# A change to a kernel

A Trainium2 kernel in Tile. Each change is traced through the code before it is run; then its result is given, and at the end why.

## The inputs

From the reference program:

~~~python
D_MODEL = 2048
BATCH = 1
SEQ = 256
DEPTH = 2
N_MIXERS = 3
PLE_DIM = 256
FFN_DIM = ((8 * D_MODEL + 3 * 256 - 1) // (3 * 256)) * 256
RMS_EPS = 1e-6
ROPE_THETA = 500000.0
NEG_INF = -1e30
FORCED_SCORE = 1e9
SSD_INNER = 2 * D_MODEL
SSD_HEAD_DIM = 64
SSD_HEADS = SSD_INNER // SSD_HEAD_DIM
SSD_GROUPS = 8
SSD_STATE = 128
SSD_CONV = 4
SSD_CHUNK = 128
SSD_CONV_DIM = SSD_INNER + 2 * SSD_GROUPS * SSD_STATE
SSD_PROJ = SSD_INNER + SSD_CONV_DIM + SSD_HEADS
LRU_WIDTH = D_MODEL
LRU_BLOCK_DIM = 256
LRU_BLOCKS = LRU_WIDTH // LRU_BLOCK_DIM
LRU_CONV = 4
LRU_C = 8.0
NSA_HEAD_DIM = 128
NSA_HEADS = D_MODEL // NSA_HEAD_DIM
NSA_KV_GROUPS = 4
NSA_HPG = NSA_HEADS // NSA_KV_GROUPS
NSA_QDIM = NSA_HEADS * NSA_HEAD_DIM
NSA_KVDIM = NSA_KV_GROUPS * NSA_HEAD_DIM
NSA_PROJ = NSA_QDIM + 6 * NSA_KVDIM + 3 * NSA_HEADS
ROT_DIM = NSA_HEAD_DIM // 4
CMP_LEN = 32
CMP_STRIDE = 16
SEL_LEN = 64
SEL_TOPK = 16
WINDOW = 512
Q_BLOCK = 128
N_NSA = DEPTH // N_MIXERS
~~~

The reference program's inputs, by name, type and shape:

~~~text
x: float32 [1, 256, 2048]
p: float32 [2, 1, 256, 256]
positions: int32 [1, 256]
norm_mix: float32 [2, 2048]
norm_ffn: float32 [2, 2048]
norm_ple: float32 [2, 2048]
w_ple_up: float32 [2, 256, 2048]
w_ple_gate: float32 [2, 2048, 2048]
w_ffn_in: float32 [2, 2048, 11264]
w_ffn_out: float32 [2, 5632, 2048]
norm_final: float32 [2048]
ssd_in_proj: float32 [1, 2048, 10304]
ssd_conv_w: float32 [1, 4, 6144]
ssd_conv_b: float32 [1, 6144]
ssd_dt_bias: float32 [1, 64]
ssd_a_log: float32 [1, 64]
ssd_d: float32 [1, 64]
ssd_norm: float32 [1, 4096]
ssd_out_proj: float32 [1, 4096, 2048]
lru_in_proj: float32 [1, 2048, 4096]
lru_conv_w: float32 [1, 4, 2048]
lru_conv_b: float32 [1, 2048]
lru_wa: float32 [1, 8, 256, 256]
lru_ba: float32 [1, 2048]
lru_wx: float32 [1, 8, 256, 256]
lru_bx: float32 [1, 2048]
lru_a_param: float32 [1, 2048]
lru_out_proj: float32 [1, 2048, 2048]
nsa_in_proj: float32 [0, 2048, 5168]
nsa_cmp_pe: float32 [0, 2, 32, 128]
nsa_cmp_w1: float32 [0, 2, 4096, 128]
nsa_cmp_w2: float32 [0, 2, 128, 128]
nsa_out_proj: float32 [0, 2048, 2048]
~~~

## The kernel

This version passes the check below.

~~~python
from collections import deque
from contextlib import ExitStack
import numpy as np
import concourse.bass as bass
import concourse.tile as tile
from concourse import mybir
from concourse._compat import with_exitstack
from concourse.masks import make_identity
F32 = mybir.dt.float32
F32R = mybir.dt.float32r
I32 = mybir.dt.int32
AF = mybir.ActivationFunctionType
ALU = mybir.AluOpType
P = 128
T = 256
D = 2048
KT = D // P
FFN = 5632
EPS = 1e-6
PW = 512
NB = PW // P
KG = 2
RUN = 16
_VEC = {}
_n = 0
for _name, _w in (
    ("norm_mix", 32), ("norm_ffn", 32), ("norm_ple", 32), ("norm_final", 16),
    ("ssd_cw", 4 * 48), ("ssd_cb", 48), ("ssd_norm", 32), ("ssd_d", 32),
    ("lru_cw", 64), ("lru_cb", 16), ("lru_ba", 16), ("lru_bx", 16), ("lru_ap", 16),
    ("dt_bias", 1), ("a_log", 1),
):
    _VEC[_name] = _n
    _n += _w
NVEC = _n
class Trunk:
    def __init__(self, ctx, tc):
        self.tc, self.nc = tc, tc.nc
        nc = self.nc
        pool = lambda name, bufs, **kw: ctx.enter_context(tc.tile_pool(name=name, bufs=bufs, **kw))
        self.const = pool("const", 1)
        self.act = pool("act", 48)
        self.wraw = pool("wraw", 5)
        self.wsp = pool("wsp", 4)
        self.tmp = pool("tmp", 2)
        self.ssd = pool("ssd", 2)
        self.ps = pool("ps", 8, space=bass.MemoryType.PSUM)
        self.side = deque()
        self.credit = 0.0
        self.last_table = None
        self.post = deque()
        c = self.const
        self.ident = c.tile([P, P], F32, name="ident")
        make_identity(nc, self.ident)
        self.identr = c.tile([P, P], F32R, name="identr")
        nc.vector.tensor_copy(self.identr, self.ident)
        self.sel = c.tile([P, 64], F32R, name="sel")
        nc.vector.tensor_tensor(self.sel, self.ident[:, :64], self.ident[:, 64:], ALU.add)
        self.ones = c.tile([P, P], F32, name="ones")
        nc.vector.memset(self.ones, 1.0)
        warm = c.tile([P, 1], F32, name="warm")
        nc.scalar.activation(warm, self.ones[:, :1], AF.Identity)
        mask = self.act.tile([P, 256], F32, name="mask", tag="a")
        nc.gpsimd.memset(mask, 0.0)
        for o in (0, P):
            nc.gpsimd.affine_select(
                out=mask[:, o:o + P], in_=mask[:, o:o + P],
                compare_op=ALU.is_ge, fill=-1e30, base=0, pattern=[[1, P]], channel_multiplier=-1)
        self.mask = c.tile([P, 256], F32R, name="maskr")
        nc.vector.tensor_copy(self.mask, mask)
        self.vecs = c.tile([P, NVEC], F32, name="vecs")
        self.h = c.tile([P, KT, T], F32, name="h")
    def vec(self, name, i=0):
        o = _VEC[name] + i
        return self.vecs[:, o:o + 1]
    def table(self, out, in_, func, **kw):
        i = self.nc.scalar.activation(out, in_, func, **kw).ins
        if self.last_table is not None:
            self.tc.add_manual_dep(
                i, self.last_table.name,
                mybir.DependencyInfo(mybir.DependencyClass.NoSync, mybir.DependencyReason.DATA),
                reason="table order")
        self.last_table = i
    def bank(self):
        return self.ps.tile([P, 512], F32, name="bank", tag="bank")
    @staticmethod
    def advance(queue):
        while queue:
            try:
                next(queue[0])
                return
            except StopIteration:
                queue.popleft()
    def pump(self, n):
        self.credit = min(self.credit + n, n + 1)
        while self.credit >= 1:
            self.credit -= 1
            self.advance(self.side)
    def drain_post(self):
        while self.post:
            self.advance(self.post)
    def drain_side(self):
        while self.side:
            self.advance(self.side)
    def split(self, src):
        nc = self.nc
        x = self.act.tile([P, 2 * T], F32R, name="x", tag="a")
        nc.scalar.copy(x[:, :T], src)
        nc.vector.tensor_tensor(x[:, T:], src, x[:, :T].bitcast(F32), ALU.subtract)
        return x
    def split_scaled(self, src, w):
        nc = self.nc
        x = self.act.tile([P, 2 * T], F32R, name="x", tag="a")
        nc.scalar.activation(x[:, :T], src, AF.Copy, scale=w)
        nc.vector.scalar_tensor_tensor(x[:, T:], src, w, x[:, :T].bitcast(F32), ALU.mult, ALU.subtract)
        return x
    def total(self, b, t=None):
        nc = self.nc
        s = self.tmp.tile([P, T], F32, name="s", tag="s", bufs=3)
        nc.scalar.copy(s, b[:, T:])
        if t is None:
            t = self.tmp.tile([P, T], F32, name="t", tag="t", bufs=7)
        nc.vector.tensor_tensor(t, b[:, :T], s, ALU.add)
        return t
    def totals(self, banks):
        return [self.total(b) for b in banks]
    def scaled(self, t, r):
        self.nc.vector.tensor_tensor(t, t, r, ALU.mult)
        return t
    def square_add(self, acc, src, first):
        nc = self.nc
        if first:
            nc.scalar.activation(acc, src, AF.Square)
        else:
            q = self.tmp.tile([P, T], F32, name="q", tag="q")
            nc.scalar.activation(q, src, AF.Square)
            nc.vector.tensor_tensor(acc, acc, q, ALU.add)
    def rstd(self, acc, n, out, wait=4, last=False):
        nc = self.nc
        yield
        yield
        b = self.bank()
        for c in range(2):
            for i, a in enumerate(acc):
                nc.tensor.matmul(b[:, c:c + 1], a[:, c * P:(c + 1) * P], self.ones[:, 0:1],
                                 start=c + i == 0, stop=i == len(acc) - 1, skip_group_check=True)
        st = lambda name, dt=F32: self.tmp.tile([P, 2], dt, name=name, tag=name)
        v, t, hv = st("rs_v"), st("rs_t"), st("rs_h")
        nc.vector.tensor_scalar(v, b[:, 0:2], 1.0 / n, EPS, ALU.mult, ALU.add)
        nc.vector.tensor_scalar(hv, v, -0.5, None, ALU.mult)
        y = st("rs_y", I32)
        cur = y.bitcast(F32)
        if last:
            self.table(t, v, AF.Sqrt)
            nc.vector.reciprocal(cur, t)
        else:
            g = st("rs_g", I32)
            nc.vector.tensor_scalar(g, v.bitcast(I32), 1, None, ALU.logical_shift_right)
            nc.vector.tensor_scalar(y, g, -1, 0x5F3759DF, ALU.mult, ALU.add)
        for i in range(1 if last else 3):
            nc.vector.tensor_tensor(t, cur, cur, ALU.mult)
            nc.vector.tensor_tensor(t, t, hv, ALU.mult)
            nxt = st(f"rs_y{i % 2}")
            nc.vector.scalar_tensor_tensor(nxt, t, 1.5, cur, ALU.add, ALU.mult)
            cur = nxt
        dg = self.tmp.tile([P, 2, P], F32, name="dg", tag="dg", bufs=1)
        for c in range(2):
            nc.vector.tensor_scalar(dg[:, c, :], self.ident, cur[:, c:c + 1], None, ALU.mult)
        for _ in range(wait):
            yield
        b2 = self.bank()
        for c in range(2):
            nc.tensor.matmul(b2[:, c * P:(c + 1) * P], self.ones, dg[:, c, :],
                             start=c == 0, stop=True, skip_group_check=True)
        if last:
            out.append(b2[:, :T])
        else:
            r = self.tmp.tile([P, T], F32, name="r", tag="r", bufs=3)
            nc.scalar.copy(r, b2[:, :T])
            out.append(r)
    def weights(self, w, width=PW, kt=KG, also=None):
        nc = self.nc
        raw = self.wraw.tile([P, kt, width], F32, name="raw", tag="raw")
        nc.sync.dma_start(raw, w)
        if also:
            also()
        n = max(1, 1024 // width)
        for k in range(0, kt, n):
            hi = self.wsp.tile([P, n, width], F32R, name="hi", tag="hi")
            lo = self.wsp.tile([P, n, width], F32R, name="lo", tag="lo")
            src = raw[:, k:k + n, :]
            nc.scalar.copy(hi, src)
            nc.vector.tensor_tensor(lo, src, hi.bitcast(F32), ALU.subtract)
            yield [(hi[:, i, :], lo[:, i, :]) for i in range(n)]
    def panel(self, w, xs, pump=1.4, kt=KG, nb=NB, pre=None, post=True, apart=False):
        nc = self.nc
        banks = [self.bank() for _ in range(nb)]
        nk = w.shape[0] * kt
        todo = []
        size = RUN // nb
        count = [0, 0]
        def product(j, k, part, lo):
            b, x, wt = banks[j], xs[k], part[lo][:, j * P:(j + 1) * P]
            if lo:
                nc.tensor.matmul(b[:, T:], wt, x[:, :T], start=False, stop=k == nk - 1, skip_group_check=True)
            else:
                nc.tensor.matmul(b, wt, x, start=k == 0, stop=False, skip_group_check=True)
            count[0] += 1 if lo else 2
            while count[0] >= 3 * nb * (count[1] + 1):
                count[1] += 1
                if post:
                    self.advance(self.post)
                self.pump(pump)
        def group(last):
            if last and apart:
                for j in range(nb):
                    for lo in (0, 1):
                        for k, part in todo:
                            product(j, k, part, lo)
            else:
                for k, part in todo:
                    for j in range(nb):
                        product(j, k, part, 0)
                order = [(j, k, part) for k, part in todo for j in range(nb)]
                if last:
                    order.sort(key=lambda o: o[0])
                for j, k, part in order:
                    product(j, k, part, 1)
            todo.clear()
        k = 0
        for g in range(w.shape[0]):
            for parts in self.weights(w[g], nb * P, kt, pre and (lambda: pre(g))):
                for part in parts:
                    todo.append((k, part))
                    k += 1
                    if len(todo) == size or k == nk:
                        group(k == nk)
        if post:
            self.drain_post()
        return banks
    def norm_block(self, i, norm, layer, square=True):
        hb = self.h[:, i, :]
        if i == 0:
            self.u = []
        if norm != "norm_final":
            self.u.append(self.split_scaled(hb, self.vec(norm, layer * KT + i)))
        if square:
            self.norm_square(i, norm == "norm_final" and i == KT - 1)
        if norm == "norm_final":
            self.nc.scalar.activation(hb, hb, AF.Copy, scale=self.vec(norm, i))
    def norm_square(self, i, apart=False):
        if i == 0 or apart:
            self.acc = [] if i == 0 else self.acc
            self.acc.append(self.tmp.tile([P, T], F32, name="acc", tag="acc"))
        self.square_add(self.acc[-1], self.h[:, i, :], i == 0 or apart)
    def norm_end(self, last=False):
        out, acc = [], self.acc
        yield from self.rstd(acc, D, out, last=last)
        self.r = out[0]
    def add_to_h(self, i, t):
        hb = self.h[:, i, :]
        self.nc.vector.tensor_tensor(hb, hb, t, ALU.add)
    def out_product(self, w, xs, norm, layer, pump=1.25, between=None, panels=range(D // PW)):
        for n in panels:
            if between:
                between(n)
            for j, t in enumerate(self.totals(self.panel(w[n], xs, pump))):
                self.add_to_h(n * NB + j, t)
                if norm:
                    self.norm_block(n * NB + j, norm, layer)
    def conv(self, t, cw, cb, ntap, i, out):
        nc = self.nc
        nc.scalar.activation(out, t, AF.Identity, bias=self.vec(cb, i), scale=self.vec(cw, 3 * ntap + i))
        for d in (1, 2, 3):
            nc.vector.scalar_tensor_tensor(out[:, d:], t[:, :T - d], self.vec(cw, (3 - d) * ntap + i),
                                           out[:, d:], ALU.mult, ALU.add)
    def softplus(self, v, n):
        nc = self.nc
        e, s, q, p = (self.act.tile([P, n], F32, name=f"sp{k}", tag="a") for k in range(4))
        nc.vector.tensor_scalar(s, v, -1.0, None, ALU.mult)
        nc.vector.tensor_tensor(s, s, v, ALU.min)
        self.table(e, s, AF.Exp)
        nc.vector.tensor_scalar(s, e, 2.0, None, ALU.add)
        nc.vector.reciprocal(s, s)
        nc.vector.tensor_tensor(s, s, e, ALU.mult)
        nc.vector.tensor_tensor(q, s, s, ALU.mult)
        nc.vector.tensor_scalar(p, q, 2.0 / 17.0, None, ALU.mult)
        for k in (15, 13, 11, 9, 7, 5, 3):
            nc.vector.scalar_tensor_tensor(p, p, 2.0 / k, q, ALU.add, ALU.mult)
        nc.vector.scalar_tensor_tensor(p, p, 2.0, s, ALU.add, ALU.mult)
        nc.vector.tensor_scalar(s, v, 0.0, None, ALU.max)
        nc.vector.tensor_tensor(p, p, s, ALU.add)
        return p
    def ssd_mixer(self, w_dt, w_in, w_out, load):
        nc = self.nc
        u = self.u = []
        pool = self.ssd
        bc = [self.act.tile([P, 2, T], F32, name=f"bc{i}", tag="a") for i in range(8)]
        y, done = {}, []
        def conv_silu(j, t, out):
            c = self.tmp.tile([P, T], F32, name="c", tag="c", bufs=3)
            self.conv(t, "ssd_cw", "ssd_cb", 48, j, c)
            self.table(out, c, AF.Silu)
        def bc_part(n, ts, first=False):
            if first:
                for i in range(0, KT, 4):
                    for k in range(i, i + 4):
                        self.norm_square(k)
                    yield
                yield from self.norm_end()
            for j, t in enumerate(ts):
                i = n * NB + j
                conv_silu(32 + i, self.scaled(t, self.r), bc[i // 2][:, i % 2, :])
                yield
                yield
        def dt_part(t):
            t = self.scaled(t, self.r)
            v = self.act.tile([P, T], F32, name="dt_v", tag="a")
            nc.vector.tensor_scalar(v, t, self.vec("dt_bias"), None, ALU.add)
            dt = self.softplus(v, T)
            yield
            a = pool.tile([P, 1], F32, name="a_neg", tag="a_neg", bufs=1)
            self.table(a, self.vec("a_log"), AF.Exp)
            nc.vector.tensor_scalar(a, a, -1.0, None, ALU.mult)
            adt = self.act.tile([P, T], F32, name="adt", tag="a")
            nc.vector.tensor_scalar(adt, dt, a, None, ALU.mult)
            cs = self.act.tile([P, 384], F32, name="cs", tag="a")
            for c in range(2):
                nc.vector.tensor_tensor_scan(cs[:, c * P:(c + 1) * P], self.ones, adt[:, c * P:(c + 1) * P],
                                             0.0, ALU.mult, ALU.add)
            nc.vector.tensor_scalar(cs[:, 256:], cs[:, P:256], cs[:, P - 1:P], None, ALU.add)
            csr = pool.tile([P, 384], F32R, name="csr", tag="csr", bufs=1)
            nc.scalar.copy(csr, cs)
            nc.vector.tensor_tensor(csr[64:, :], cs[64:, :], csr[64:, :].bitcast(F32), ALU.subtract)
            yield
            yield
            b = self.bank()
            for i, src in enumerate((dt[:, :P], dt[:, P:], cs[:, :P], cs[:, P:256])):
                nc.tensor.transpose(b[:, i * P:(i + 1) * P], src, self.ident)
            dts = pool.tile([P, 2, P], F32, name="dts", tag="dts", bufs=1)
            ncs = pool.tile([P, 2, P], F32, name="ncs", tag="ncs", bufs=1)
            nc.vector.tensor_copy(dts, b[:, :256])
            nc.vector.tensor_scalar(ncs, b[:, 256:], -1.0, None, ALU.mult)
            self.csr, self.dts, self.ncs = csr, dts, ncs
            yield
        def of0(t):
            return t[:, :384].rearrange("p (a b) -> p a b", a=3)[:, 0:3:2, :]
        def group(g, ts):
            xs = [self.act.tile([P, 2, T], F32, name=f"xs{i}", tag="a") for i in range(2)]
            xs = [t[:, i, :] for t in xs for i in range(2)]
            for j, t in enumerate(ts):
                conv_silu(g * NB + j, self.scaled(t, self.r), xs[j])
                yield
            b = self.bank()
            bt, ct = bc[g // 2][:, g % 2, :], bc[4 + g // 2][:, g % 2, :]
            nc.tensor.matmul(of0(b), bt[:, :P], ct, start=True, stop=True, skip_group_check=True)
            nc.tensor.matmul(b[:, P:256], bt[:, P:], ct[:, P:], start=False, stop=True, skip_group_check=True)
            cm = pool.tile([P, 384], F32, name="cm", tag="cm")
            nc.scalar.copy(cm, b[:, :384])
            xdt = []
            yield
            for c in range(2):
                yield
                b = self.bank()
                for j in range(NB):
                    nc.tensor.transpose(b[:, j * P:(j + 1) * P], xs[j][:, c * P:(c + 1) * P], self.ident)
                x = self.act.tile([P, PW], F32, name="xdt", tag="a")
                nc.vector.tensor_tensor(
                    x.rearrange("p (h c) -> p h c", h=8), b.rearrange("p (h c) -> p h c", h=8),
                    self.dts[:, c, g * 8:g * 8 + 8].unsqueeze(2).to_broadcast([P, 8, 64]), ALU.mult)
                xdt.append(x)
            yield
            es = []
            for j in range(NB + 1):
                cur, es = es, []
                if j < NB:
                    for hh in range(2):
                        hd = g * 8 + j * 2 + hh
                        rb = self.bank()
                        nc.tensor.matmul(rb[:, :256], self.identr, self.mask, start=True, stop=False,
                                         skip_group_check=True)
                        nc.tensor.matmul(rb[:, :384], self.sel[:, hd:hd + 1].to_broadcast([P, P]), self.csr,
                                         start=False, stop=True, skip_group_check=True)
                        e = pool.tile([P, 384], F32, name="e", tag="e", bufs=3)
                        self.table(of0(e), of0(rb), AF.Exp, bias=self.ncs[:, 0, hd:hd + 1])
                        self.table(e[:, P:256], rb[:, P:256], AF.Exp, bias=self.ncs[:, 1, hd:hd + 1])
                        nc.vector.tensor_tensor(e, e, cm, ALU.mult)
                        es.append(e)
                        yield
                if j > 0:
                    i = j - 1
                    yb = self.bank()
                    for hh, e in enumerate(cur):
                        ch = slice(i * P + hh * 64, i * P + hh * 64 + 64)
                        o = yb[hh * 64:hh * 64 + 64, :]
                        nc.tensor.matmul(o[:, :256], xdt[0][:, ch], of0(e), start=True, stop=False,
                                         skip_group_check=True)
                        nc.tensor.matmul(o[:, P:256], xdt[1][:, ch], e[:, P:256], start=False, stop=True,
                                         skip_group_check=True)
                    if i % 2 == 0:
                        y[g, i // 2] = self.act.tile([P, 2, T], F32, name="y", tag="a")
                    nc.vector.scalar_tensor_tensor(y[g, i // 2][:, i % 2, :], xs[i],
                                                   self.vec("ssd_d", g * NB + i), yb[:, :256],
                                                   ALU.mult, ALU.add)
                    if i == NB - 1:
                        done.append(g)
                    yield
        def gated(g, ts):
            while len(done) <= g:
                self.advance(self.side)
            acc = self.tmp.tile([P, T], F32, name="gacc", tag="gacc", bufs=1)
            for j, t in enumerate(ts):
                self.scaled(t, self.r)
                z = self.tmp.tile([P, T], F32, name="c", tag="c", bufs=3)
                self.table(z, t, AF.Silu)
                yj = y[g, j // 2][:, j % 2, :]
                nc.vector.tensor_tensor(yj, yj, z, ALU.mult)
                self.square_add(acc, yj, j == 0)
                yield
            out = []
            yield from self.rstd([acc], 512, out)
            for j in range(NB):
                t = self.tmp.tile([P, T], F32, name="c", tag="c", bufs=3)
                nc.vector.scalar_tensor_tensor(t, y[g, j // 2][:, j % 2, :], self.vec("ssd_norm", g * NB + j),
                                               out[0], ALU.mult, ALU.mult)
                yn.append(self.split(t))
                yield
        ts = self.totals(self.panel(w_in[18], u, pre=load))
        self.post.append(bc_part(2, ts, True))
        ts = self.totals(self.panel(w_in[19], u))
        self.post.append(bc_part(3, ts))
        ts = self.totals(self.panel(w_dt, u, kt=8, nb=1, post=False))
        self.side.append(dt_part(ts[0]))
        for n in (0, 1):
            ts = self.totals(self.panel(w_in[16 + n], u, pump=0.3))
            self.post.append(bc_part(n, ts))
        for g in range(8):
            ts = self.totals(self.panel(w_in[8 + g], u, pump=1.35))
            self.side.append(group(g, ts))
        yn = []
        for g in range(8):
            banks = self.panel(w_in[g], u)
            self.post.append(gated(g, self.totals(banks)))
        self.out_product(w_out, yn, "norm_ffn", 0)
    def lru_mixer(self, w_in, w_gates, w_out):
        nc, u = self.nc, self.u
        sp = self.softplus_neg_a()
        xc, xop = [], []
        def convs(n, ts):
            if n == 0:
                yield from self.norm_end()
            for j, t in enumerate(ts):
                self.scaled(t, self.r)
                i = n * NB + j
                if i % 2 == 0:
                    xc.append(self.act.tile([P, 2, T], F32, name="xc", tag="a"))
                c = xc[-1][:, i % 2, :]
                self.conv(t, "lru_cw", "lru_cb", 16, i, c)
                yield
                xop.append(self.split(c))
                yield
            self.side.append(gates(n))
        hs = []
        def gates(q):
            quad = lambda name: [t[:, i, :] for t in [
                self.act.tile([P, 2, T], F32, name=f"{name}{k}", tag="a") for k in range(2)] for i in range(2)]
            rt, it = quad("rt"), quad("it")
            for m, (bias, dst) in enumerate((("lru_ba", rt), ("lru_bx", it))):
                ws = [t for ts in self.weights(w_gates[q, m], T, 4) for t in ts]
                for blk in range(2):
                    for j in range(2):
                        b = self.bank()
                        for k in range(2):
                            hi, lo = ws[blk * 2 + k]
                            x = xop[q * 4 + blk * 2 + k]
                            nc.tensor.matmul(b, hi[:, j * P:(j + 1) * P], x,
                                             start=k == 0, stop=False, skip_group_check=True)
                            nc.tensor.matmul(b[:, T:], lo[:, j * P:(j + 1) * P], x[:, :T],
                                             start=False, stop=k == 1, skip_group_check=True)
                        t = self.total(b)
                        self.table(dst[blk * 2 + j], t, AF.Sigmoid,
                                             bias=self.vec(bias, q * 4 + blk * 2 + j))
                        yield
            th, at = quad("th"), quad("at")
            for j in range(4):
                i = q * 4 + j
                self.table(th[j], rt[j], AF.Tanh, scale=sp[1][:, i:i + 1])
            yield
            for j in range(4):
                i = q * 4 + j
                self.table(at[j], rt[j], AF.Exp, scale=sp[0][:, i:i + 1])
            yield
            for j in range(4):
                i = q * 4 + j
                a = at[j]
                e2 = self.tmp.tile([P, T], F32, name="c", tag="c", bufs=3)
                nc.vector.tensor_tensor(e2, a, a, ALU.mult)
                nc.vector.scalar_tensor_tensor(th[j], e2, 1.0, th[j], ALU.add, ALU.mult)
                nc.vector.tensor_tensor(it[j], it[j], xc[i // 2][:, i % 2, :], ALU.mult)
                yield
            for j in range(4):
                self.table(th[j], th[j], AF.Sqrt, scale=2.0 ** 60)
            yield
            for j in range(4):
                bt = th[j]
                nc.vector.scalar_tensor_tensor(bt, bt, 2.0 ** -30, it[j], ALU.mult, ALU.mult)
                if j % 2 == 0:
                    hs.append(self.act.tile([P, 2, T], F32, name="hs", tag="a"))
                nc.vector.tensor_tensor_scan(hs[-1][:, j % 2, :], at[j], bt, 0.0, ALU.mult, ALU.add)
                yield
        ys = [], []
        def gated(n, gt):
            for t in gt:
                self.table(t, self.scaled(t, self.r), AF.Gelu_apprx_tanh)
            yield
            for j, t in enumerate(gt):
                i = n * NB + j
                nc.vector.tensor_tensor(t, t, hs[i // 2][:, i % 2, :], ALU.mult)
                ys[n // 2].append(self.split(t))
                yield
        for kind, n in (("x", 0), ("x", 1), ("g", 0), ("x", 2), ("g", 1), ("x", 3), ("o", 0), ("o", 1),
                        ("g", 2), ("g", 3), ("o", 2), ("o", 3), ("o", 4), ("o", 5), ("o", 6), ("o", 7)):
            if kind == "x":
                self.post.append(convs(n, self.totals(self.panel(w_in[4 + n], u, pump=1.15))))
            elif kind == "g":
                gt = [self.act.tile([P, 2, T], F32, name=f"gt{i}", tag="a") for i in range(2)]
                gt = [t[:, i, :] for t in gt for i in range(2)]
                for b, t in zip(self.panel(w_in[n], u, pump=1.15), gt):
                    self.total(b, t)
                self.side.append(gated(n, gt))
            else:
                m = n // 4
                while len(ys[m]) < 8:
                    self.advance(self.side)
                self.out_product(w_out[:, 4 * m:4 * m + 4], ys[m], "norm_ffn" if m else None, 1,
                                 pump=0.8, panels=(n % 4,))
    def softplus_neg_a(self):
        nc, pool = self.nc, self.const
        v = pool.tile([P, KT], F32, name="ap_v")
        o = _VEC["lru_ap"]
        nc.vector.tensor_scalar(v, self.vecs[:, o:o + KT], -1.0, None, ALU.mult)
        p = self.softplus(v, KT)
        neg = pool.tile([P, KT], F32, name="ap_neg")
        pos = pool.tile([P, KT], F32, name="ap_pos")
        nc.vector.tensor_scalar(neg, p, -8.0, None, ALU.mult)
        nc.vector.tensor_scalar(pos, p, 8.0, None, ALU.mult)
        return neg, pos
    def ffn(self, layer, w_in, w_out, between):
        nc, u = self.nc, self.u
        def gate(ts, gs, first):
            if first:
                yield from self.norm_end()
            for t in ts:
                s = self.tmp.tile([P, T], F32, name="sg", tag="sg", bufs=4)
                self.table(s, self.scaled(t, self.r), AF.Silu)
                nc.vector.tensor_tensor(s, s, self.r, ALU.mult)
                gs.append(s)
                yield
        def hidden(ts, gs, hid):
            for t, s in zip(ts, gs):
                nc.vector.tensor_tensor(t, t, s, ALU.mult)
                hid.append(self.split(t))
                yield
        for g0, g1 in ((0, 6), (6, 11)):
            hid = []
            for n in range(g0, g1):
                gs = []
                self.post.append(gate(self.totals(self.panel(w_in[2 * n], u)), gs, n == 0))
                self.post.append(hidden(self.totals(self.panel(w_in[2 * n + 1], u)), gs, hid))
            last = g1 == 11
            self.out_product(w_out[:, 2 * g0:2 * g1], hid, "norm_ple" if last else None, layer,
                             between=between if last else None)
    def ple_up(self, n, w_up, pt, up):
        for j, b in enumerate(self.panel(w_up[n], pt, kt=2)):
            if j % 2 == 0:
                up.append(self.act.tile([P, 2, T], F32, name="up", tag="a"))
            self.total(b, up[-1][:, j % 2, :])
    def ple(self, w_gate, up, norm, nlayer):
        nc, u = self.nc, self.u
        def gate(n, ts):
            if n == 0:
                yield from self.norm_end()
            for j, t in enumerate(ts):
                i = n * NB + j
                self.table(t, self.scaled(t, self.r), AF.Sigmoid)
                nc.vector.tensor_tensor(t, t, up[i // 2][:, i % 2, :], ALU.mult)
                self.add_to_h(i, t)
                self.norm_block(i, norm, nlayer)
                yield
                yield
                yield
        for n in range(D // PW):
            last = norm == "norm_final" and n == D // PW - 1
            ts = self.totals(self.panel(w_gate[n], u, apart=last))
            self.post.append(gate(n, ts))
        self.drain_post()
@with_exitstack
def trunk(ctx, tc, xT, pT, vecs, w_dt, w_ssd_in, w_ssd_out, w_lru_in, w_lru_gates, w_lru_out,
          w_ffn_in, w_ffn_out, w_ple_up, w_ple_gate, out):
    nc = tc.nc
    k = Trunk(ctx, tc)
    def load(g):
        if g == 0:
            nc.sync.dma_start(k.vecs[:, :32], vecs[:, :32])
        nc.sync.dma_start(k.h[:, g * 2:g * 2 + 2, :], xT[:, g * 2:g * 2 + 2, :])
        if g == 7:
            nc.sync.dma_start(k.vecs[:, 32:], vecs[:, 32:])
        for i in range(g * 2, g * 2 + 2):
            k.u.append(k.split_scaled(k.h[:, i, :], k.vec("norm_mix", i)))
    for layer in range(2):
        if layer == 0:
            k.ssd_mixer(w_dt, w_ssd_in, w_ssd_out, load)
        else:
            k.lru_mixer(w_lru_in, w_lru_gates, w_lru_out)
        up, ops = [], []
        def between(n):
            if n == 0:
                pt = k.act.tile([P, 2, T], F32, name="pt", tag="a")
                nc.sync.dma_start(pt, pT[:, layer])
                ops.extend(k.split(pt[:, i, :]) for i in range(2))
            elif n == 1:
                k.ple_up(0, w_ple_up[layer], ops, up)
                k.ple_up(1, w_ple_up[layer], ops, up)
            elif n == 2:
                k.ple_up(2, w_ple_up[layer], ops, up)
                k.ple_up(3, w_ple_up[layer], ops, up)
        k.ffn(layer, w_ffn_in[layer], w_ffn_out[layer], between)
        k.ple(w_ple_gate[layer], up, "norm_final" if layer else "norm_mix", 1 - layer)
    for _ in k.norm_end(True):
        pass
    i = 0
    for n in (1, 2, 3, 4, 4, 2):
        o = k.h[:, i:i + n, :]
        nc.vector.tensor_tensor(o, o, k.r.unsqueeze(1).to_broadcast([P, n, T]), ALU.mult)
        nc.sync.dma_start(out[:, i:i + n, :], o)
        i += n
def _tiles(w, kg=KG, pw=PW):
    k, n = w.shape
    return np.ascontiguousarray(w.reshape(k // (P * kg), kg, P, n // pw, pw).transpose(3, 0, 2, 1, 4))
def _cols(v):
    return v.reshape(-1, P).T
def _layout(a):
    f = {}
    x = a["x"][0]
    f["xT"] = x.reshape(T, KT, P).transpose(2, 1, 0)
    f["pT"] = a["p"][:, 0].reshape(2, T, 2, P).transpose(3, 0, 2, 1)
    heads = lambda v: np.concatenate([v, v]).reshape(P, 1)
    vec = {
        "norm_mix": _cols(a["norm_mix"]), "norm_ffn": _cols(a["norm_ffn"]), "norm_ple": _cols(a["norm_ple"]),
        "norm_final": _cols(a["norm_final"]), "ssd_cw": _cols(a["ssd_conv_w"][0]),
        "ssd_cb": _cols(a["ssd_conv_b"][0]), "ssd_norm": _cols(a["ssd_norm"][0]),
        "ssd_d": _cols(np.repeat(a["ssd_d"][0], 64)), "lru_cw": _cols(a["lru_conv_w"][0]),
        "lru_cb": _cols(a["lru_conv_b"][0]), "lru_ba": _cols(a["lru_ba"][0]), "lru_bx": _cols(a["lru_bx"][0]),
        "lru_ap": _cols(a["lru_a_param"][0]), "dt_bias": heads(a["ssd_dt_bias"][0]),
        "a_log": heads(a["ssd_a_log"][0]),
    }
    f["vecs"] = np.concatenate([vec[n] for n in _VEC], axis=1)
    w = a["ssd_in_proj"][0]
    dt = w[:, 10240:]
    f["w_dt"] = np.concatenate([dt, dt], axis=1).reshape(2, 8, P, P).transpose(0, 2, 1, 3)
    f["w_ssd_in"] = _tiles(w[:, :10240])
    f["w_ssd_out"] = _tiles(a["ssd_out_proj"][0])
    f["w_lru_in"] = _tiles(a["lru_in_proj"][0])
    g = np.stack([a["lru_wa"][0], a["lru_wx"][0]])
    f["w_lru_gates"] = g.reshape(2, 4, 4, P, T).transpose(1, 0, 3, 2, 4)
    f["w_lru_out"] = _tiles(a["lru_out_proj"][0])
    fi = a["w_ffn_in"].reshape(2, D, 2, 11, PW).transpose(0, 1, 3, 2, 4).reshape(2, D, 2 * FFN)
    f["w_ffn_in"] = np.stack([_tiles(fi[i]) for i in range(2)])
    f["w_ffn_out"] = np.stack([_tiles(a["w_ffn_out"][i]) for i in range(2)])
    f["w_ple_up"] = np.stack([_tiles(a["w_ple_up"][i], 2) for i in range(2)])
    f["w_ple_gate"] = np.stack([_tiles(a["w_ple_gate"][i]) for i in range(2)])
    return {n: np.ascontiguousarray(v) for n, v in f.items()}
def kernel(**inputs):
    import concourse.bacc as bacc
    from concourse.bass_utils import run_bass_kernel_spmd
    nc = bacc.Bacc("TRN2", target_bir_lowering=False, num_devices=1)
    arrays, args = {}, {}
    for name, v in _layout({n: np.asarray(v) for n, v in inputs.items()}).items():
        arrays[f"in_{name}_dram"] = v
        args[name] = nc.dram_tensor(f"in_{name}_dram", v.shape, mybir.dt.from_np(v.dtype),
                                    kind="ExternalInput").ap()
    out = nc.dram_tensor("out_0_dram", (P, KT, T), F32, kind="ExternalOutput").ap()
    with tile.TileContext(nc) as tc:
        trunk(tc, out=out, **args)
    r = run_bass_kernel_spmd(nc, [arrays], core_ids=[0])
    y = r.results[0]["out_0_dram"]
    return np.ascontiguousarray(y.transpose(2, 1, 0).reshape(1, T, D))
~~~

## The check

Each version is built for the chip and then run in the instruction-level simulator with its race detector on. The run must end, and the outputs must be finite and agree with the reference within bounds. A version can fail by a data race, a semaphore race, a deadlock, NaN or inf, wrong values, a read of memory that it has not written, or a refusal by the build. The simulator fills memory that was never written with NaN and refuses most reads of bytes that still belong to an earlier tile. Tile gives a tile its slot at its first write; tiles of one tag take their slots in the order in which the code first writes them, while other ready work may be reordered; a deadlock over slots is found when the kernel is built.

## Change 1, to the kernel above

~~~diff
--- before.py
+++ after.py
@@ -370,40 +370,44 @@
                 xdt.append(x)
             yield
             es = []
-            for j in range(NB + 1):
-                cur, es = es, []
-                if j < NB:
+            def decays(j):
+                for hh in range(2):
+                    hd = g * 8 + j * 2 + hh
+                    rb = self.bank()
+                    nc.tensor.matmul(rb[:, :256], self.identr, self.mask, start=True, stop=False,
+                                     skip_group_check=True)
+                    nc.tensor.matmul(rb[:, :384], self.sel[:, hd:hd + 1].to_broadcast([P, P]), self.csr,
+                                     start=False, stop=True, skip_group_check=True)
+                    e = pool.tile([P, 384], F32, name="e", tag="e", bufs=8)
+                    self.table(of0(e), of0(rb), AF.Exp, bias=self.ncs[:, 0, hd:hd + 1])
+                    self.table(e[:, P:256], rb[:, P:256], AF.Exp, bias=self.ncs[:, 1, hd:hd + 1])
+                    nc.vector.tensor_tensor(e, e, cm, ALU.mult)
+                    es.append(e)
+                    yield
+            def outputs(j):
+                yb = self.bank()
+                for i in (j, j + 1):
                     for hh in range(2):
-                        hd = g * 8 + j * 2 + hh
-                        rb = self.bank()
-                        nc.tensor.matmul(rb[:, :256], self.identr, self.mask, start=True, stop=False,
-                                         skip_group_check=True)
-                        nc.tensor.matmul(rb[:, :384], self.sel[:, hd:hd + 1].to_broadcast([P, P]), self.csr,
-                                         start=False, stop=True, skip_group_check=True)
-                        e = pool.tile([P, 384], F32, name="e", tag="e", bufs=3)
-                        self.table(of0(e), of0(rb), AF.Exp, bias=self.ncs[:, 0, hd:hd + 1])
-                        self.table(e[:, P:256], rb[:, P:256], AF.Exp, bias=self.ncs[:, 1, hd:hd + 1])
-                        nc.vector.tensor_tensor(e, e, cm, ALU.mult)
-                        es.append(e)
-                        yield
-                if j > 0:
-                    i = j - 1
-                    yb = self.bank()
-                    for hh, e in enumerate(cur):
+                        e = es[i * 2 + hh]
                         ch = slice(i * P + hh * 64, i * P + hh * 64 + 64)
-                        o = yb[hh * 64:hh * 64 + 64, :]
-                        nc.tensor.matmul(o[:, :256], xdt[0][:, ch], of0(e), start=True, stop=False,
+                        o = yb[hh * 64:hh * 64 + 64, (i - j) * T:(i - j + 1) * T]
+                        nc.tensor.matmul(o, xdt[0][:, ch], of0(e), start=i == j, stop=False,
                                          skip_group_check=True)
                         nc.tensor.matmul(o[:, P:256], xdt[1][:, ch], e[:, P:256], start=False, stop=True,
                                          skip_group_check=True)
-                    if i % 2 == 0:
-                        y[g, i // 2] = self.act.tile([P, 2, T], F32, name="y", tag="a")
-                    nc.vector.scalar_tensor_tensor(y[g, i // 2][:, i % 2, :], xs[i],
-                                                   self.vec("ssd_d", g * NB + i), yb[:, :256],
-                                                   ALU.mult, ALU.add)
-                    if i == NB - 1:
-                        done.append(g)
-                    yield
+                t = y[g, j // 2] = self.act.tile([P, 2, T], F32, name="y", tag="a")
+                for i in (j, j + 1):
+                    nc.vector.scalar_tensor_tensor(t[:, i - j, :], xs[i], self.vec("ssd_d", g * NB + i),
+                                                   yb[:, (i - j) * T:(i - j + 1) * T], ALU.mult, ALU.add)
+                yield
+            yield from decays(0)
+            yield from decays(1)
+            yield from decays(2)
+            yield from outputs(0)
+            yield from decays(3)
+            yield
+            yield from outputs(2)
+            done.append(g)
         def gated(g, ts):
             while len(done) <= g:
                 self.advance(self.side)
@@ -672,7 +676,7 @@
 def kernel(**inputs):
     import concourse.bacc as bacc
     from concourse.bass_utils import run_bass_kernel_spmd
-    nc = bacc.Bacc("TRN2", target_bir_lowering=False, num_devices=1)
+    nc = bacc.Bacc("TRN2", target_bir_lowering=False, num_devices=1, dynamic_dma_scratch_size=1024)
     arrays, args = {}, {}
     for name, v in _layout({n: np.asarray(v) for n, v in inputs.items()}).items():
         arrays[f"in_{name}_dram"] = v
~~~

### Trace

1. The hunks, in order.
 - The pair loop `for j in range(NB + 1)` in `group` becomes two local generators, `decays(j)` and `outputs(j)`. `es` is now one list for the whole group. Tag `e` in pool `ssd` goes from `bufs=3` to `bufs=8`.
 - `outputs(j)` writes two blocks, `i = j` and `j + 1`, into one bank `yb` at columns `(i - j) * T`. `start=i == j` replaces `start=True`. One `y` tile is made per call, and two vector instructions fill it.
 - A driver runs decays 0, 1, 2, outputs 0, decays 3, a bare yield, outputs 2, then `done.append(g)`.
 - `bacc.Bacc(...)` gains `dynamic_dma_scratch_size=1024`.

2. Names. `decays` reads `g`, `cm`, `es`, `of0`, `pool` and `self`; `es = []` stands before it and it only appends, so there is no local rebinding. `outputs` binds its own `yb`, `e`, `ch`, `o`, `t`; `xs` and `xdt` come from `group` and are complete before the first `decays`. `y` and `done` belong to `ssd_mixer`. `t = y[g, j // 2] = ...` stores under keys (g,0) for j=0 and (g,1) for j=2, the two keys that `gated` reads as `y[g, j // 2]`. Every name resolves.

3. Index of `es`. decays(0) appends entries 0,1; decays(1) 2,3; decays(2) 4,5; decays(3) 6,7. outputs(0) reads `es[i * 2 + hh]` with i=0,1, hence 0..3, with six entries present. outputs(2) reads 4..7, with eight present. Head `hd = g*8 + j*2 + hh` pairs with channels `i*128 + hh*64`, as `xdt` lays out 8 heads of 64. Middle case: i=1, hh=1 takes es[3], head g*8+3, channels 192..255. Correct.

4. Does one bank hold two accumulation groups safely? For j=0, partitions 0..63 are written first (hh=0):
 - i=0: `start=True` writes columns 0..255, clearing the written-bits of the whole bank on quadrants 0 and 1. Then `o[:, P:256]` adds on columns 128..255, whose bits are now set.
 - hh=1, i=0: the same on quadrants 2 and 3; its start leaves quadrants 0 and 1 alone.
 - i=1, hh=0: `start=False` on columns 256..511. Those bits were cleared in this bank by the first start and nothing has written them since, so the matmul overwrites and sets. Then `o[:, P:256]`, bank columns 384..511, adds.
 - i=1, hh=1: likewise on quadrants 2 and 3.
 The Trainium skill's PSUM page gives this rule: a first matmul clears bits over the 2 KiB bank on the written quadrants, and a later group in disjoint columns whose bits are clear overwrites. No start follows the first in either half, so no partial sum loses its bits. The matmuls of TensorE write in issue order, by the same page. Stale contents of the reused bank therefore do not leak in.

5. Shapes. `o` is [64, 256] for both blocks: (i-j)*256 to (i-j+1)*256 ends at 512, one full bank of fp32. `of0(e)` is [128, 2, 128], 256 elements, as before. `xdt[0][:, ch]` is [128, 64]; outputs start at partition 0 or 64, legal column tiles. Contraction is over all 128 partitions, so the row-tile collision case does not arise.

6. Evacuation. Two `scalar_tensor_tensor` read `yb[:, 0:256]` and `yb[:, 256:512]`, one PSUM tensor input each; `xs[i]` is SBUF. They write `t[:, 0, :]` and `t[:, 1, :]`, so the whole `y` tile is covered. They come after all eight matmuls in program order, and Tile orders engines per bank. There is no second PSUM input and no unguarded bank sharing.

7. Can the `e` slots lock up? A group makes exactly 8 tiles and 8 slots exist. Entries 0..3 are last read in outputs(0), 4..7 in outputs(2). `self.side` is a FIFO and `advance` steps only `queue[0]`, so group g+1 traces its first `e` after outputs(2) of group g. Every release a new `e` needs lies earlier in the program. The table chain set by `add_manual_dep` also follows program order. No cycle here. Each `rb` is released by its own two activations, and the `yb` matmuls come as one segment; PSUM demand per group drops from four output banks to two.

8. Pacing and `done`. The old tail had 12 segments ending in yields, with `done` set in the twelfth. The new tail has 6 + 1 + 2 + 1 + 1 = 11 yields, and `done.append(g)` runs in the twelfth resumption, before StopIteration. `advance` then pops the generator and enters the next group in the same call, so groups run one step sooner. `gated` loops `while len(done) <= g`, advancing `side`; all eight groups are queued before any `gated` exists, so the loop ends. The append precedes the pop, so the last group is recorded too.

9. Does the earlier pace overfill `act`, 48 slots? At the end of the groups: 16 of `u`, 8 `bc`, 16 `y`, 2 `xs`, 2 `xdt` = 44. During the gates, before the last panel ends: `u` 16, `yn` 28, the last `y` 2 = 46. Within a group, `xs` and `xdt` were already held until the last outputs; `y` is not made earlier in a way that adds a tile. The program-order peak stays at or under 48.

10. SBUF space, in bytes per partition.
 - const: ident, identr, ones 1536; sel 256; warm 32; mask 1024; vecs 562 × 4 padded 2272; h 16384; ap tiles 192: 21696.
 - act 48 × 2048 = 98304. wraw 5 × 4096 = 20480. wsp 2 tags × 4 × 4096 = 32768.
 - tmp: s 3072, t 7168, q 2048, seven rs tags 448, dg 1024, r 3072, acc 2048, c 3072, gacc 1024, sg 4096: 27072.
 - ssd: a_neg 32, csr 1536, dts 1024, ncs 1024, cm 3072, e now 8 × 1536 = 12288: 18976.
 The sum is 219296; before, with e at 4608, it was 211616. The SBUF page gives 224 KiB with 16 KiB of descriptor scratch reserved: about 208 KiB. The old total fits by about 1,200 and the new one would exceed that. With the reserve at 1024 the limit becomes about 223 KiB, leaving about 8,900. The two hunks belong together.

11. Does anything need that scratch? It serves software descriptor generation on GpSimd. Every transfer in the code is `nc.sync.dma_start`, on the hardware path; the GpSimd lines are `memset` and `affine_select`. `make_identity` is not printed. It runs unchanged, and a DMA there is not shown. How the builder validates 1024 is not shown either; that is the remaining doubt.

12. Weighing. Values are summed in the same order as before, so numerics do not move. The riskiest new access is the `start=False` matmul into columns 256..511 of a recycled bank; `start=i == j` on the first block of each half closes it by clearing the bank's bits. Space closes through the smaller scratch. No fault was found; the forecast is a pass.

Verdict before the run: it passes the check (chance of passing: 90 in 100).

### Result

The version passed the check. It also gave the right result on a Trainium2 chip.

## Why change 1 passed

A near version produced NaN or inf:

~~~text
NonfiniteError: dt.float32@bank_1628_set:[[512, 128], [256, 2], [1, 128]]_acted has 130 nonfinite elements, 0.396728515625%
~~~

From that version to this one (the hunks that bear on the fault; 2 others are left out):

~~~diff
--- before.py
+++ after.py
@@ -52,4 +52,6 @@
         self.ident = c.tile([P, P], F32, name="ident")
         make_identity(nc, self.ident)
+        self.identr = c.tile([P, P], F32R, name="identr")
+        nc.vector.tensor_copy(self.identr, self.ident)
         self.sel = c.tile([P, 64], F32R, name="sel")
         nc.vector.tensor_tensor(self.sel, self.ident[:, :64], self.ident[:, 64:], ALU.add)
@@ -58,9 +60,12 @@
         warm = c.tile([P, 1], F32, name="warm")
         nc.scalar.activation(warm, self.ones[:, :1], AF.Identity)
-        self.mask = c.tile([P, P], F32, name="mask")
-        nc.gpsimd.memset(self.mask, 1.0)
-        nc.gpsimd.affine_select(
-            out=self.mask, in_=self.mask,
-            compare_op=ALU.is_ge, fill=0.0, base=0, pattern=[[1, P]], channel_multiplier=-1)
+        mask = self.act.tile([P, 256], F32, name="mask", tag="a")
+        nc.gpsimd.memset(mask, 0.0)
+        for o in (0, P):
+            nc.gpsimd.affine_select(
+                out=mask[:, o:o + P], in_=mask[:, o:o + P],
+                compare_op=ALU.is_ge, fill=-1e30, base=0, pattern=[[1, P]], channel_multiplier=-1)
+        self.mask = c.tile([P, 256], F32R, name="maskr")
+        nc.vector.tensor_copy(self.mask, mask)
         self.vecs = c.tile([P, NVEC], F32, name="vecs")
         self.h = c.tile([P, KT, T], F32, name="h")
@@ -351,8 +356,5 @@
             nc.tensor.matmul(b[:, P:256], bt[:, P:], ct[:, P:], start=False, stop=True, skip_group_check=True)
             cm = pool.tile([P, 384], F32, name="cm", tag="cm")
-            nc.vector.tensor_tensor(
-                cm[:, :256].rearrange("p (a b) -> p a b", a=2), b[:, :256].rearrange("p (a b) -> p a b", a=2),
-                self.mask.unsqueeze(1).to_broadcast([P, 2, P]), ALU.mult)
-            nc.scalar.copy(cm[:, 256:], b[:, 256:384])
+            nc.scalar.copy(cm, b[:, :384])
             xdt = []
             yield
@@ -368,14 +370,17 @@
                 xdt.append(x)
             yield
+            es = []
             def decays(j):
                 for hh in range(2):
                     hd = g * 8 + j * 2 + hh
                     rb = self.bank()
+                    nc.tensor.matmul(rb[:, :256], self.identr, self.mask, start=True, stop=False,
+                                     skip_group_check=True)
                     nc.tensor.matmul(rb[:, :384], self.sel[:, hd:hd + 1].to_broadcast([P, P]), self.csr,
-                                     start=True, stop=True, skip_group_check=True)
-                    e = pool.tile([P, 384], F32, name="e", tag="e", bufs=7)
+                                     start=False, stop=True, skip_group_check=True)
+                    e = pool.tile([P, 384], F32, name="e", tag="e", bufs=8)
                     self.table(of0(e), of0(rb), AF.Exp, bias=self.ncs[:, 0, hd:hd + 1])
                     self.table(e[:, P:256], rb[:, P:256], AF.Exp, bias=self.ncs[:, 1, hd:hd + 1])
-                    nc.vector.scalar_tensor_tensor(e, e, 1.0, cm, ALU.min, ALU.mult)
+                    nc.vector.tensor_tensor(e, e, cm, ALU.mult)
                     es.append(e)
                     yield
~~~

The exponent is the place most able to break. `csr` and `ncs` give cs[t] − cs[s]. cs falls with time, because `a` is negated, so entries with t < s have positive exponents. Here `nc.tensor.matmul(rb[:, :256], self.identr, self.mask, start=True, stop=False` puts −1e30 on them first, and the `self.sel` matmul with `start=False` adds onto it, so `AF.Exp` gives 0. `cm` needs no mask of its own.

The near version had no such matmul. It took Exp of the bare differences and limited them afterwards with `ALU.min` and a 0/1 mask folded into `cm`. Its message fits the first `self.table`: [[512, 128], [256, 2], [1, 128]] is `of0(rb)`, and 130 of 32768 elements is 0.396728515625 %. The name "acted" and that pattern point to the activation result: inf in columns 0 to 127, since the cross block at 256 to 383 has no positive exponent, and the added −1e30, which ends the fault, falls only on entries with t < s. The deciding rule, nonfinite values fail even if clamped later, comes from the message and the check. The mask lines already stood in the kernel before change 1, which moves them intact into `decays`. The two-block bank `yb` is kept right by `start=i == j`, by the PSUM page's bit rule.

The trace in hindsight. Steps 4 and 10 carried the forecast: the bank's written-bits and the space freed for eight `e` slots. The exponent's mask, which the near version shows to matter, was never examined.

Step 10: "vecs 562 × 4 padded 2272" is false. The widths sum to 546, so 2208; the totals become 219232 and 211552, with about 9,000 and about 1,300 bytes spare.

Step 9: "At the end of the groups: 16 of `u`, 8 `bc`" is false. Each `bc` is last read by the `cm` matmuls, so none remains there, and the sum without them is 36, not 44. Its clause that `xs` was held until the last outputs is also false for one tile: that of `xs[0]` and `xs[1]` is last read when block 1 is evacuated. Its bound still holds.

Step 11 rested on the unprinted `make_identity` and on how the builder takes 1024; the result settles both for this build.

To carry over. When a masked exponential is moved or reshaped, check that the large negative mask is added before the Exp, since a clamp or a 0/1 mask afterwards leaves the overflow in the intermediate. When two blocks share a PSUM bank and quadrant, check that no matmul has start set while another block there is still to be added to.
